# A change to a kernel

A Trainium2 kernel in raw Bass. Each change is traced through the code before it is run; then its result is given, and at the end why.

## The inputs

From the reference program:

~~~python
D_MODEL = 1024
BATCH = 1
SEQ = 256
DEPTH = 1
GRID_W = 64
ATT_HEADS = 8
ATT_KV_HEADS = 2
ATT_HEAD_DIM = 64
ATT_WIDTH = ATT_HEADS * ATT_HEAD_DIM
ATT_KV_WIDTH = ATT_KV_HEADS * ATT_HEAD_DIM
Q_BLOCK = 128
ROPE_THETA = 10000.0
HG_HEADS = 4
HG_DK = 128
HG_DV = 128
HG_WIDTH_K = HG_HEADS * HG_DK
HG_WIDTH_V = HG_HEADS * HG_DV
HG_CHUNK = 64
N_BRANCH = 2
IN_SPLITS = (ATT_WIDTH, ATT_KV_WIDTH, ATT_KV_WIDTH,
             HG_WIDTH_K, HG_WIDTH_K, HG_WIDTH_K, HG_WIDTH_V, HG_WIDTH_V,
             N_BRANCH * D_MODEL)
IN_WIDTH = sum(IN_SPLITS)
PEER_HEADS = 8
PEER_NKEYS = 128
PEER_N_EXPERTS = PEER_NKEYS * PEER_NKEYS
PEER_DKEY = 256
PEER_TOPK = 16
PEER_TOKEN_BLOCK = 128
PLE_DIM = 256
EPS = 1e-6
ATTN_WIDTH = D_MODEL // 2
ATTN_HEAD_DIM = 64
N_ATTN_HEADS = ATTN_WIDTH // ATTN_HEAD_DIM
MLSTM_WIDTH = D_MODEL - ATTN_WIDTH
N_MLSTM_HEADS = 4
MLSTM_HEAD_DIM = MLSTM_WIDTH // N_MLSTM_HEADS
MLSTM_CHUNK = 64
CONV_WIDTH = 4
ATTN_BLOCK = 128
N_MOD = 6
def setup_inputs(seed=0):
    out = dict(first_inputs(seed))
    for name, value in second_inputs(seed + 1).items():
        if name != "x":
            out[name + "_2"] = value
    return out
def setup_inputs(seed=0):
    import zlib
    import numpy as np
    out = dict(_drawn_inputs(seed))
    spreads = {}
    factors = {'norm_mix': 2.936,
     'q_norm': 8.0,
     'k_norm': 8.0,
     'hg_lb_raw': 5.286,
     'hg_out_norm': 3.672,
     'norm_ple': 66.32,
     'g_mix_2': 4.669,
     'b_conv_2': 31.896,
     'b_igate_2': 64.0,
     'q_norm_g_2': 8.0,
     'k_norm_g_2': 8.0,
     'mlstm_norm_g_2': 30.745,
     'g_ffn_2': 12.958,
     'norm_ffn': 3.111}
    for name, (base, spread) in spreads.items():
        noise = np.random.default_rng([zlib.crc32(name.encode()), seed]).standard_normal(out[name].shape)
        drawn = base * np.exp(spread * noise) if base else spread * noise
        out[name] = __import__('jax').numpy.asarray(drawn.astype(out[name].dtype))
    for name, factor in factors.items():
        out[name] = (out[name] * factor).astype(out[name].dtype)
    return out
~~~

## The kernel

This version passes the check below. Parts that the changes do not touch are left out, as marked.

~~~python
from contextlib import ExitStack
import numpy as np
import concourse.bass as bass
from concourse import mybir
F32 = mybir.dt.float32
U32 = mybir.dt.uint32
U8 = mybir.dt.uint8
ALU = mybir.AluOpType
ACT = mybir.ActivationFunctionType
AX = mybir.AxisListType.X
P = 128
S = 256
NB = S // P
D = 1024
KD = D // P
EPS = 1e-6
HD = 64
AH, AKV = 8, 2
GH = 4
LEVELS = 8
PH = 8
TOPK = 16
NKEYS = 128
SLOTS = PH * TOPK
HALF = 8
U_RING, V_RING, DIAG_RING = 8, 8, 8
FF = 2816
FC = FF // P
NEG = -3.0e38
W_SLOTS = 3
TILE = KD * 512
ADA_PARTS = (0, 1, 2, 3, 6, 7, 8, 9, 4, 5, 10, 11)
LATE = 9
EARLY = 6
ADA_AT = {0: 3, 2: 4, 4: 5}
PLE_SCALE, PLE_TURN, PLE_GATE, PLE_ADD = PH + 2, PH + 4, PH + 6, PH + 7
SEARCH_END = 6
GELU_C = 0.7978845608028654
C_ROPE = 0
C_LOGC = C_ROPE + NB * 64
C_TRI = C_LOGC + NB * S
C_IOTA = C_TRI + S
C_IDENT = C_IOTA + TOPK
C_SEL = C_IDENT + P
C_ONE = C_SEL + GH * P
C_END = C_ONE + 1
L_LB = 0
L_CONV = 16
L_CONVB = 48
L_C = 56
L_IF = 64
L_MIX, L_PLE = 66, 74
L_ADA = 82
L_GAIN2 = 114
L_EPS = 130
L_END = 131
def tile_list():
    ada = [(f"ada{i}", KD, 512, "w_ada", 0, 512 * ADA_PARTS[i]) for i in range(12)]
    t, at = [ada[0]], 0
    for n, w in (("q", 512), ("kv", 256), ("hq", 512), ("hf", 512), ("hb", 512), ("hi", 512), ("hg", 512),
                 ("g0", 512), ("g1", 512), ("g2", 512), ("g3", 512)):
        t.append(("in_" + n, KD, w, "w_in", 0, at))
        at += w
    t += ada[1:EARLY]
    t += [("up_att", 4, D, "w_up_att", 0, 0), ("up_hg", 4, D, "w_up_hg", 0, 0)]
    t += [(f"out{i}", KD, 512, "w_out", 0, 512 * i) for i in range(2)]
    t += [(f"peer_q{i}", KD, 512, "peer_wq", 0, 512 * i) for i in range(4)]
    t += [("peer_q0b", KD, 512, "peer_wq", 0, 0), ("ple_proj", 2, D, "ple_proj", 0, 0)]
    t += ada[EARLY:]
    t += [(f"ple{i}", KD, 512, "ple_gate", 0, 512 * i) for i in range(2)]
    t += [("in2_" + n, KD, 512, "w_in_2", 0, 512 * i) for i, n in enumerate(("q", "k", "v", "qm", "km"))]
# ... lines 72 to 77 left out
    t += [(f"down{i}", min(4, FC - 4 * i), D, "w_down", 512 * i, 0) for i in range(6)]
    return t
TILES = tile_list()
TILE_NO = {t[0]: n for n, t in enumerate(TILES)}
def ada_products(i):
    return [(f"ada{i}",)] + ([("ada_col", i - 1)] if i not in (0, 1, EARLY) and i <= 8 else [])
def product_list():
    def turned(n):
        return [(n, b, h) for b in range(NB) for h in range(2)]
    def half(n, b):
        return [(n, b, h) for h in range(2)]
    def rows(n):
        return [(n, b) for b in range(NB)]
    def cols(n, halves=2):
        return [(n, h) for h in range(halves)]
    p = [("ada0",)] + turned("n1T") + [("ada_col", 0)]
    p += rows("in_q") + rows("in_kv") + cols("in_hq") + cols("in_hf") + cols("in_hb")
# ... lines 95 to 103 left out
    for n, lv in enumerate(reversed(range(LEVELS))):
        for i in range(made, ADA_AT.get(n, made)):
            p += ada_products(i)
        made = ADA_AT.get(n, made)
        p += [("g_A", lv, b, d) for d in range(2) for b in (range(NB) if lv < LEVELS - 1 else [0])]
    p += [("g_O", 0), ("g_O", 1)] + ada_products(EARLY - 1)
    p += [("g_OT", 0), ("g_OT", 1), ("ada_col", EARLY - 1)]
    p += [(n, b, h) for b in range(NB) for h in range(2) for n in ("up_att", "up_hg")]
    p += turned("mT") + rows("out0") + rows("out1")
    p += half("n2T", 0) + [("peer_q0", 0), ("peer_q1", 0), ("keys", 0, 0), ("peer_q2", 0), ("keys", 0, 1)]
    p += half("n2T", 1) + [("peer_q3", 0), ("keys", 0, 2), ("keys", 0, 3)]
    p += [("peer_q1", 1), ("peer_q2", 1), ("keys", 1, 1), ("peer_q3", 1), ("keys", 1, 2), ("peer_q0b", 1)]
    p += [("keys", 1, 3), ("keys", 1, 0)]
    p += [("ple_proj", b, h) for b in range(NB) for h in range(2)]
    for i in range(EARLY, 12):
        p += ada_products(i)
    p += half("experts", 0) + half("n3T", 0) + [("ple0", 0), ("ple1", 0)] + half("experts", 1)
    p += half("n4T", 0) + [("in2_q", 0)] + half("n3T", 1) + [("ple0", 1), ("ple1", 1), ("in2_k", 0)]
    p += half("n4T", 1) + [("in2_q", 1), ("in2_k", 1)] + rows("in2_v") + cols("in2_qm") + cols("in2_km")
    p += [("d_qT", b) for b in range(NB)] + [("d_kT", b) for b in range(NB)] + [("in2_if",)] + rows("in2_vm")
    p += [("d_S", b, i, g) for b in range(NB) for i in range(2) for g in range(2)] + rows("in2_og")
    p += [("m_cols",), ("m_M", 0), ("m_M", 1)] + [("m_S", h) for h in range(GH)]
    p += [("d_PT", 0, 0, q) for q in range(2)] + [("d_Y", 0)]
    p += [("d_PT", 1, sb, q) for sb in range(NB) for q in range(2)]
    for b in range(NB):
        p += [("m_num", b), ("m_den", b)]
    p += [("d_Y", 1)]
    p += half("catT", 0) + [("out2_0", 0)] + half("catT", 1) + [("out2_0", 1)] + rows("out2_1") + turned("n5T")
    for i in range(6):
        for n in (f"gate{i}", f"up{i}"):
            p += cols(n, 2 if i < 5 else 1)
    p += [("down", b, h) for b in range(NB) for h in range(2)]
    return p
PLAN = {name: n for n, name in enumerate(product_list())}
def two_blocks(nc, a, out):
    with ExitStack() as ctx:
        def sb(name, cols, dt=F32):
            return ctx.enter_context(nc.sbuf_tensor(name, [P, cols], dt))
        def sem(name):
            return ctx.enter_context(nc.semaphore(name))
        x_t = sb("x_t", NB * D)
        big = sb("big", 30720)
        rows2 = sb("rows2", 2 * D)
        const = sb("const", C_END)
        lmask = sb("lmask", LEVELS * 2 * P, U8)
        gqk = sb("gqk", 10 * HD)
# ... lines 150 to 160 left out
        wring = sb("wring", W_SLOTS * TILE)
        c_rep_t = sb("c_rep", KD * P)
        ps = ctx.enter_context(nc.psum_tensor("ps", [P, 8, 512], F32))
        def at(t, lo, n):
            return t[:, lo:lo + n]
        x = x_t[:, :].rearrange("p (b d) -> p b d", b=NB)
        c_rep = c_rep_t[:, :].rearrange("p (c n) -> p c n", c=KD)
        hT = at(big, 0, KD * S).rearrange("p (c t) -> p c t", c=KD)
        gts = at(big, 2048, 4096).rearrange("p (b n) -> p b n", b=NB)
# ... lines 170 to 176 left out
        AT = at(big, 14848, 2048).rearrange("p (s h t) -> p s h t", s=NB, h=GH)
# ... lines 178 to 181 left out
        R = 20480
# ... lines 183 to 190 left out
        E = [at(big, R, 2048), rows2[:, :]]
        qd = [at(big, R + 2048 + 4096 * i, 2048).rearrange("p (d n) -> p d n", d=2) for i in range(2)]
        kd = [at(big, R + 4096 + 4096 * i, 2048).rearrange("p (d n) -> p d n", d=2) for i in range(2)]
        o_t = at(big, R, 1024).rearrange("p (b n) -> p b n", b=NB)
        o_sq = at(big, R + 1024, 512)
        merged = at(big, R + 2048, 2048).rearrange("p (b n) -> p b n", b=NB)
        tmp = at(big, R + 4096, 512)
        h2T = [at(big, lo, D).rearrange("p (c t) -> p c t", c=KD) for lo in (0, 26624)]
        pqT = [at(big, lo, 2048).rearrange("p (n t) -> p n t", n=16) for lo in (2048, 20480)]
        sc = [at(big, lo, 2048).rearrange("p (n k) -> p n k", n=16) for lo in (6144, 16384)]
        cand = at(big, 18432, 2048).rearrange("p (h i j) -> p h i j", h=PH, i=TOPK)
        hot = at(big, 18432, 2048)
        mod = at(big, 20480, 2 * D).rearrange("p (j d) -> p j d", j=2)
        ada_rows = [at(big, 512 * (i % 4) if 0 < i < EARLY else 22528 + 512 * (i % 2), 512) for i in range(8)]
        subkeys = at(big, 12288, 2 * PH * NKEYS)
        top_v = at(big, 23552, 256).rearrange("p (n k) -> p n k", n=16)
        top_i = at(big, 23808, 256).bitcast(U32).rearrange("p (n k) -> p n k", n=16)
        top_f = at(big, 24064, 256).rearrange("p (h s k) -> p h s k", h=PH, s=2)
        best_v = at(big, 24320, 128).rearrange("p (h k) -> p h k", h=PH)
        best_i = at(big, 24448, 128).bitcast(U32).rearrange("p (h k) -> p h k", h=PH)
        pos_u = at(big, 24576, 256).bitcast(U32).rearrange("p (s n) -> p s n", s=2)
        pos_f = at(big, 24832, 256).rearrange("p (s n) -> p s n", s=2)
        part = at(big, 25088, 256).rearrange("p (s n) -> p s n", s=2)
        two_in = at(big, 25344, 512)
        cut = at(rows2, D, 512)
        two_v = at(big, 25856, 2 * TOPK).rearrange("p (n k) -> p n k", n=2)
# ... lines 217 to 237 left out
        DT1 = at(big, 17408, 512).rearrange("p (h t) -> p h t", h=GH)
        gl = at(big, 17920, 2560).rearrange("p (r t) -> p r t", r=10)
        cat = at(big, 26624, 2048).rearrange("p (b n) -> p b n", b=NB)
        hm_sq = at(big, 17920, 512)
        gT = at(big, 2048, FC * S).rearrange("p (c t) -> p c t", c=FC)
        ff_e = at(big, 7680, 512)
        tmp2 = at(big, 19456, 1024)
        h3T = at(big, 16384, KD * S).rearrange("p (c t) -> p c t", c=KD)
        ident = at(const, C_IDENT, P)
        iota = at(const, C_IOTA, TOPK)
        tri = at(const, C_TRI, S)
        one = at(const, C_ONE, 1)
        eps = at(lane, L_EPS, 1)
        lbs = at(small, 0, 24)
        lb, one_lb = at(small, 24, 8), at(small, 32, 8)
        mx1, sum1 = at(small, 40, 16), at(small, 56, 16)
        g_max, g_sum = at(small, 72, 8), at(small, 80, 8)
        mx2, sum2 = at(small, 88, 16), at(small, 104, 16)
        mcols, emt, den = at(small, 120, 16), at(small, 136, 8), at(small, 144, 8)
        a_dot = at(small, 152, HALF)
        ge = [at(small, 160 + 8 * i, HALF) for i in range(4)]
        w_now = at(small, 192, 2 * HALF)
        c_e, c_s = at(small, 208, 8), at(small, 216, 8)
        modc = at(small, 224, 4 * KD)
        product_done = sem("product_done")
# ... lines 263 to 294 left out
        def bank(name, n=512, lo=0):
            return ps[:, PLAN[name] % 8, lo:lo + n]
        def wait_product(eng, *name):
            eng.wait_ge(product_done, PLAN[name] + 1)
        def wait_moved(eng, *name):
            eng.wait_ge(bank_emptied[PLAN[name] % 8], PLAN[name] // 8 + 1)
        def emptied(*name):
            return bank_emptied[PLAN[name] % 8]
        STATS = [(n, b) for n in ("norm0", "a", "g", "norm1") for b in range(NB)]
        STATS += [("norm2", 0), ("norm3", 0), ("norm2", 1), ("norm3", 1)]
        STATS += [(n, b) for n in ("da", "m", "norm4") for b in range(NB)]
        STAT = [{"a": 10, "g": 4, "da": 16, "m": 4}.get(n, 1) for n, _ in STATS]
        STAT_AT = [sum(STAT[:i]) for i in range(len(STAT))]
        A_STAT, G_STAT, DA_STAT, M_STAT = (STATS.index((n, 0)) for n in ("a", "g", "da", "m"))
        GROUPED = [n for n, w in enumerate(STAT) if w > 1]
        def norm_stat(k, b):
            return STATS.index((f"norm{k}", b))
        def stat(t, n):
            return t[:, STAT_AT[n]:STAT_AT[n] + STAT[n]]
        block = ctx.enter_context(nc.Block())
        @block.sync
        def _(sp):
            sp.dma_start(lane[:, :], a["lane"]).then_inc(lane_landed, 16)
            sp.dma_start(x, a["x"].rearrange("(b p) d -> p b d", p=P)).then_inc(x_landed, 16)
            for n, (name, k, w, src, r0, c0) in enumerate(TILES):
# ... lines 320 to 332 left out
                if n == 0:
                    sp.dma_start(const[:, :], a["const"]).then_inc(const_landed, 16)
                    sp.dma_start(gqk[:, 0:512].rearrange("p (h n) -> p h n", h=AH),
                                 a["q_norm"].partition_broadcast(P).unsqueeze(1).to_broadcast([P, AH, HD]))\
# ... lines 337 to 349 left out
        def _(pe):
            made = [0]
            def reserved(*name):
                n = PLAN[name]
                pe.wait_ge(bank_emptied[n % 8], n // 8)
                return ps[:, n % 8, :]
            def begin(*name):
                n = PLAN[name]
                assert n == made[0], (name, n, made[0])
                made[0] += 1
                if n >= 8:
                    pe.wait_ge(bank_emptied[n % 8], n // 8)
                return ps[:, n % 8, :]
            def tile(name, k, w):
                n = TILE_NO[name]
                pe.wait_ge(tile_landed[n % W_SLOTS], 16 * (n // W_SLOTS + 1))
                slot = n % W_SLOTS * TILE
                return wring[:, slot:slot + k * w].rearrange("p (c n) -> p c n", c=k)
            def turn(name, src, blocks=range(NB)):
                for b in blocks:
                    for h in range(2):
                        o = begin(name, b, h)
                        for c in range(4):
                            last = nc.tensor.transpose(o[:, c * P:(c + 1) * P],
                                                       src[:, b, (4 * h + c) * P:(4 * h + c + 1) * P], ident)
                        last.then_inc(product_done, 1)
            def by_rows(name, lhs, k=KD, w=512, wide=512, blocks=range(NB)):
                wt = tile(name, k, wide)
                for b in blocks:
                    for c0 in range(0, wide, w):
                        o = begin(*((name, b) if wide == w else (name, b, c0 // w)))
                        for c in range(k):
                            last = nc.tensor.matmul(o[:, 0:w], lhs[:, c, b * P:(b + 1) * P], wt[:, c, c0:c0 + w],
                                                    start=(c == 0), stop=(c == k - 1))
                        last.then_inc(product_done, 1)
            def by_cols(name, w=512):
                wt = tile(name, KD, w)
                for h in range(w // 256):
                    o = begin(name, h)
                    for c2 in range(2):
                        for c in range(KD):
                            n0 = (2 * h + c2) * P
                            last = nc.tensor.matmul(o[:, c2 * S:(c2 + 1) * S], wt[:, c, n0:n0 + P], hT[:, c, :],
                                                    start=(c == 0), stop=(c == KD - 1))
                    last.then_inc(product_done, 1)
            def wait_turned(name, blocks=range(NB)):
                for b in blocks:
                    for h in range(2):
                        wait_moved(pe, name, b, h)
            def ada_part(i):
                wt = tile(f"ada{i}", KD, 512)
                o = begin(f"ada{i}")
                for c in range(KD):
                    last = nc.tensor.matmul(o, c_rep[:, c, :], wt[:, c, :], start=(c == 0), stop=(c == KD - 1))
                last.then_inc(product_done, 1)
                if i not in (0, 1, EARLY) and i <= 8:
                    ada_col(i - 1)
            def ada_col(i):
                wait_moved(pe, f"ada{i}")
                o = begin("ada_col", i)
                for n in range(4):
                    last = nc.tensor.matmul(o[:, n:n + 1], ada_rows[i][:, n * P:(n + 1) * P], ident[:, 0:1],
                                            start=True, stop=True)
                last.then_inc(product_done, 1)
            pe.wait_ge(c_ready, 1)
            ada_part(0)
            pe.wait_ge(const_landed, 16)
            pe.wait_ge(h_ready, 2)
            turn("n1T", h_t)
            ada_col(0)
            wait_turned("n1T")
            by_rows("in_q", hT)
            by_rows("in_kv", hT, w=256, wide=256)
            for n in ("in_hq", "in_hf", "in_hb"):
                by_cols(n)
            for n in ("in_hi", "in_hg", "in_g0", "in_g1", "in_g2", "in_g3"):
                by_rows(n, hT)
            pe.wait_ge(a_rot, 2)
            for b in range(NB):
                o = begin("a_qT", b)
                for j in range(4):
                    last = nc.tensor.transpose(o[:, j * P:(j + 1) * P], qn[:, b, j * P:(j + 1) * P], ident)
                last.then_inc(product_done, 1)
            o = begin("a_kT")
            for b in range(NB):
                last = nc.tensor.transpose(o[:, b * P:(b + 1) * P], qn[:, b, 512:640], ident)
            last.then_inc(product_done, 1)
            wait_moved(pe, "a_qT", 0)
            wait_moved(pe, "a_qT", 1)
            wait_moved(pe, "a_kT")
            for b in range(NB):
                for i in range(2):
                    for g in range(AKV):
                        o = begin("a_S", b, i, g)
                        r = slice(g * HD, (g + 1) * HD)
                        for j in range(2):
                            last = nc.tensor.matmul(o[:, j * S:(j + 1) * S], a_qT[r, 2 * i + j, b * P:(b + 1) * P],
                                                    a_kT[r, :], start=True, stop=True)
                        last.then_inc(product_done, 1)
            for b in range(NB):
                pe.wait_ge(a_probs, 8 * b + 8)
                for s_b in range(NB):
                    for q in range(2):
                        o = begin("a_PT", b, s_b, q)
                        for i in range(4):
                            last = nc.tensor.transpose(o[:, i * P:(i + 1) * P],
                                                       a_P[:, b, 4 * q + i, s_b * P:(s_b + 1) * P], ident)
                        last.then_inc(product_done, 1)
                for s_b in range(NB):
# ... lines 459 to 516 left out
            for b in range(NB):
                for h in range(2):
                    for name, lhs, wt in (("up_att", yT, wa), ("up_hg", oT, wh)):
                        o = begin(name, b, h)
                        for c in range(4):
                            last = nc.tensor.matmul(o, lhs[:, c, b * P:(b + 1) * P], wt[:, c, h * 512:(h + 1) * 512],
                                                    start=(c == 0), stop=(c == 3))
                        last.then_inc(product_done, 1)
# ... lines 525 to 529 left out
            def turn_query(b):
                pe.wait_ge(h_ready, 3 + b)
                turn("n2T", h_t, [b])
            def query(name, b):
                wt = tile(name, KD, 512)
                o = begin(name, b)
                for n in range(4):
                    for c in range(KD):
                        last = nc.tensor.matmul(o[:, n * P:(n + 1) * P], wt[:, c, n * P:(n + 1) * P], h2T[b][:, c, :],
                                                start=(c == 0), stop=(c == KD - 1))
                last.then_inc(product_done, 1)
            def score(b, q):
                wait_moved(pe, "peer_q0b" if b and q == 0 else f"peer_q{q}", b)
                o = begin("keys", b, q)
                for i in range(4):
                    n = 4 * q + i
                    last = nc.tensor.matmul(o[:, i * P:(i + 1) * P], pqT[b][:, n, :], subkeys[:, n * P:(n + 1) * P],
                                            start=True, stop=True)
                last.then_inc(product_done, 1)
            turn_query(0)
# ... lines 550 to 562 left out
            query("peer_q2", 1)
            score(1, 1)
            query("peer_q3", 1)
            score(1, 2)
            query("peer_q0b", 1)
            score(1, 3)
            score(1, 0)
            pe.sem_inc(v_free, V_RING)
            pe.wait_ge(pT_landed, 16)
            by_rows("ple_proj", pT, k=2, w=512, wide=D)
            for i in range(EARLY, LATE):
                ada_part(i)
            def experts(head, banks, closing=False):
                for j in range(TOPK):
                    pe.wait_ge(diag_built, head * TOPK + j + 1)
                    pe.wait_ge(v_landed[j % V_RING], (head * (TOPK // V_RING) + j // V_RING + 1) * 16)
                    for h in range(2):
                        last = nc.tensor.matmul(banks[h], diag[:, j % DIAG_RING, :],
                                                v_ring[:, j % V_RING, h * 512:(h + 1) * 512],
                                                start=False, stop=(closing and j == TOPK - 1), skip_group_check=True)
                    last.then_inc(v_free, 1)
            def residual(b, banks):
                for h in range(2):
                    nc.tensor.matmul(banks[h], ident, x[:, b, h * 512:(h + 1) * 512], start=True, stop=False,
                                     skip_group_check=True)
            banks = [reserved("experts", 0, h) for h in range(2)]
            residual(0, banks)
            for i in range(LATE, 12):
                with pe.Fori(0 if i == LATE else i - LATE + 1, i - LATE + 2) as head:
                    experts(head, banks)
                ada_part(i)
            with pe.Fori(12 - LATE + 1, PH - 1) as head:
                experts(head, banks)
            experts(PH - 1, banks, closing=True)
            for h in range(2):
                begin("experts", 0, h)
            pe.wait_ge(v_free, SLOTS + V_RING)
            pe.sem_inc(product_done, 2)
            banks = [reserved("experts", 1, h) for h in range(2)]
            residual(1, banks)
            with pe.Fori(PH, PLE_SCALE) as head:
                experts(head, banks)
            pe.wait_ge(h_ready, 5)
            turn("n3T", h_t, [0])
            with pe.Fori(PLE_SCALE, PLE_TURN) as head:
                experts(head, banks)
# ... lines 609 to 611 left out
            with pe.Fori(PLE_TURN, 2 * PH - 1) as head:
                experts(head, banks)
            experts(2 * PH - 1, banks, closing=True)
            for h in range(2):
                begin("experts", 1, h)
# ... lines 617 to 637 left out
            for name, lo in (("d_qT", 0), ("d_kT", 512)):
                for b in range(NB):
                    o = begin(name, b)
                    for j in range(4):
                        last = nc.tensor.transpose(o[:, j * P:(j + 1) * P], qk2[:, b, lo + j * P:lo + (j + 1) * P],
                                                   ident)
                    last.then_inc(product_done, 1)
            wt = tile("in2_if", KD, 8)
            o = begin("in2_if")
            for g in range(2):
# ... lines 648 to 686 left out
            def probs_turned(b):
                pe.wait_ge(d_probs, 8 * b + 8)
                P2 = (d_P0, d_P1)[b]
                for s_b in range(b + 1):
                    for q in range(2):
                        o = begin("d_PT", b, s_b, q)
                        for i in range(4):
                            last = nc.tensor.transpose(o[:, i * P:(i + 1) * P],
                                                       P2[:, 4 * q + i, s_b * P:(s_b + 1) * P], ident)
                        last.then_inc(product_done, 1)
            def attended(b):
                for s_b in range(b + 1):
                    for q in range(2):
                        wait_moved(pe, "d_PT", b, s_b, q)
                o = begin("d_Y", b)
                for h in range(AH):
                    for s_b in range(b + 1):
                        last = nc.tensor.matmul(o[:, h * HD:(h + 1) * HD], d_PT[:, s_b, h, :],
                                                va[:, s_b, h * HD:(h + 1) * HD], start=(s_b == 0), stop=(s_b == b))
                last.then_inc(product_done, 1)
# ... lines 707 to 711 left out
                def pair(s_b, h):
                    return DT0[:, h, b * P:(b + 1) * P] if s_b == 0 else DT1[:, h, :]
# ... lines 714 to 751 left out
            for i in range(6):
                k = TILES[TILE_NO[f"down{i}"]][1]
                wt = tile(f"down{i}", k, D)
                pe.wait_ge(ff_ready, min(2 * i + 2, FC // 2))
                for n, o in enumerate(outs):
                    b, h = n // 2, n % 2
                    for c in range(k):
                        f = 4 * i + c
                        last = nc.tensor.matmul(o, gT[:, f, b * P:(b + 1) * P], wt[:, c, h * 512:(h + 1) * 512],
                                                start=(f == 0), stop=(f == FC - 1))
                    if i == 5:
# ... lines 763 to 766 left out
        def _(act):
            steps = [0]
            def link(ins):
                steps[0] += 1
                ins.then_inc(act_step, 1)
                act.wait_ge(act_step, steps[0])
            def rsqrt(n):
                act.wait_ge(ms_ready, GROUPED.index(n) + 1)
                link(nc.scalar.activation(stat(lnms, n), stat(ms, n), ACT.Ln))
                nc.scalar.activation(stat(rstd, n), stat(lnms, n), ACT.Exp, scale=-0.5).then_inc(rstd_ready, 1)
            def rms(k, b):
                n = norm_stat(k, b)
                link(nc.scalar.activation(h_t[:, b, :], x[:, b, :], ACT.Square, accum_out=stat(ms, n)))
                link(nc.scalar.activation(stat(lnms, n), stat(ms, n), ACT.Ln, bias=eps, scale=1.0 / D))
                nc.scalar.activation(stat(rstd, n), stat(lnms, n), ACT.Exp, scale=-0.5).then_inc(rstd_ready, 1)
            def move(dst, *name, n=512, src=None):
                wait_product(act, *name)
                nc.scalar.activation(dst, bank(name, n) if src is None else src, ACT.Copy).then_inc(emptied(*name), 1)
            def move_turned(name):
                for b in range(NB):
                    for h in range(2):
                        o = PLAN[(name, b, h)] % 8
                        move(hT[:, 4 * h:4 * h + 4, b * P:(b + 1) * P], name, b, h,
                             src=ps[:, o, :].rearrange("p (c t) -> p c t", c=4))
            def ada_moves(i):
                if i < 8:
                    move(ada_rows[i], f"ada{i}")
                else:
                    move(mod[:, (i - 8) // 2, (i % 2) * 512:(i % 2 + 1) * 512], f"ada{i}")
                if i not in (0, 1, EARLY) and i <= 8:
                    move(modc[:, 4 * i - 4:4 * i], "ada_col", i - 1, n=4)
            act.wait_ge(lane_landed, 16)
            nc.scalar.activation(c_e, lane[:, L_C:L_C + KD], ACT.Tanh, scale=0.5).then_inc(c_exp, 1)
            act.wait_ge(lb_sub, 1)
            nc.scalar.activation(lbs[:, 0:16], lbs[:, 0:16], ACT.Exp).then_inc(lb_exp, 1)
            act.wait_ge(x_landed, 16)
            for b in range(NB):
                rms(0, b)
            move(ada_rows[0], "ada0")
            move(modc[:, 0:4], "ada_col", 0, n=4)
            rsqrt(A_STAT)
            rsqrt(A_STAT + 1)
# ... lines 809 to 817 left out
            for b in range(NB):
                move(hi[:, b, :], "in_hi", b)
            for b in range(NB):
                wait_product(act, "in_hg", b)
# ... lines 822 to 831 left out
            for b in range(NB):
                o = PLAN[("a_qT", b)] % 8
                move(a_qT[:, :, b * P:(b + 1) * P], "a_qT", b, src=ps[:, o, :].rearrange("p (c t) -> p c t", c=4))
            move(a_kT, "a_kT", n=S)
            act.wait_ge(mask_packed, 1)
            for b in range(NB):
# ... lines 838 to 860 left out
            for b in range(NB):
                rsqrt(G_STAT + b)
            ada_moves(EARLY - 1)
            for b in range(NB):
                o = PLAN[("g_OT", b)] % 8
                move(oT[:, :, b * P:(b + 1) * P], "g_OT", b, src=ps[:, o, :].rearrange("p (c t) -> p c t", c=4))
            move(modc[:, 4 * EARLY - 4:4 * EARLY], "ada_col", EARLY - 1, n=4)
            move_turned("mT")
            def query_turned(b):
                for h in range(2):
                    o = PLAN[("n2T", b, h)] % 8
                    move(h2T[b][:, 4 * h:4 * h + 4, :], "n2T", b, h, src=ps[:, o, :].rearrange("p (c t) -> p c t", c=4))
            def query_out(name, b):
                q = int(name[6])
                o = PLAN[(name, b)] % 8
                move(pqT[b][:, 4 * q:4 * q + 4, :], name, b, src=ps[:, o, :].rearrange("p (c t) -> p c t", c=4))
            def scores_out(b, q):
                o = PLAN[("keys", b, q)] % 8
                move(sc[b][:, 4 * q:4 * q + 4, :], "keys", b, q, src=ps[:, o, :].rearrange("p (c t) -> p c t", c=4))
            act.wait_ge(x_whole, 1)
            rms(1, 0)
# ... lines 882 to 898 left out
            query_out("peer_q0b", 1)
            scores_out(1, 3)
            scores_out(1, 0)
            def best(b):
                act.wait_ge(best_ready, b + 1)
                nc.scalar.activation(best_v, best_v, ACT.Exp).then_inc(best_exp, 1)
            for b in range(NB):
                for h in range(2):
                    move(pp[:, b, h * 512:(h + 1) * 512], "ple_proj", b, h)
            best(0)
            for i in range(EARLY, LATE):
                ada_moves(i)
            def spread(head):
                for half in range(2):
                    act.wait_ge(gelu_in, 2 * head + half + 1)
                    nc.scalar.activation(ge[1], ge[0], ACT.Tanh, scale=GELU_C).then_inc(gelu_exp, 1)
                    act.wait_ge(w_ready, 2 * head + half + 1)
                    for j in range(HALF):
                        act.wait_ge(v_free, head * TOPK + half * HALF + j + 1 + V_RING - DIAG_RING)
                        nc.scalar.activation(diag[:, j, :], ident, ACT.Copy,
                                             scale=w_now[:, half * HALF + j:half * HALF + j + 1])\
                          .then_inc(diag_built, 1)
            with act.Fori(0, SEARCH_END) as head:
                spread(head)
            best(1)
            for i in range(LATE, 12):
                ada_moves(i)
            with act.Fori(SEARCH_END, PH) as head:
                spread(head)
            def whole(b):
                for h in range(2):
                    move(x[:, b, h * 512:(h + 1) * 512], "experts", b, h)
                for h in range(2):
                    wait_moved(act, "experts", b, h)
                rms(2, b)
            def ple_tanh(b):
                for i in range(2):
                    wait_product(act, f"ple{i}", b)
                    if b:
                        act.wait_ge(ple_done, i + 1)
                    nc.scalar.activation(tmp2[:, i * 512:(i + 1) * 512], bank((f"ple{i}", b)), ACT.Tanh, scale=0.5)\
                      .then_inc(ple_exp, 1)
# ... lines 941 to 956 left out
            for b in range(NB):
                move(va[:, b, :], "in2_v", b)
            for c in range(2):
                act.wait_ge(conv_done, c + 1)
                nc.scalar.activation(silu_e[:, 4 * c:4 * c + 4, :], qkm[:, 4 * c:4 * c + 4, :], ACT.Tanh, scale=0.5)\
                  .then_inc(conv_exp, 1)
            for name, dst in (("d_qT", d_qT), ("d_kT", d_kT)):
                for b in range(NB):
                    o = PLAN[(name, b)] % 8
                    move(dst[:, :, b * P:(b + 1) * P], name, b, src=ps[:, o, :].rearrange("p (c t) -> p c t", c=4))
            act.wait_ge(m_abs, 1)
            link(nc.scalar.activation(gl[0:GH, 2, :], gl[0:GH, 2, :], ACT.Exp))
            nc.scalar.activation(gl[0:GH, 2, :], gl[0:GH, 2, :], ACT.Ln, bias=1.0).then_inc(m_log, 1)
            for b in range(NB):
                move(vm[:, b, :], "in2_vm", b)
            for b in range(NB):
                P2 = (d_P0, d_P1)[b]
# ... lines 974 to 1008 left out
        def _(pool):
            steps = [0]
            def link(ins):
                steps[0] += 1
                ins.then_inc(pool_step, 1)
                pool.wait_ge(pool_step, steps[0])
            pool.wait_ge(mask_landed, 16)
            nc.gpsimd.tensor_copy(lmask[:, :], lmask_f).then_inc(mask_packed, 1)
            pool.wait_ge(g_scanned, 1)
            nc.gpsimd.tensor_tensor(ksum, kk[:, 0, :], kk[:, 1, :], ALU.add).then_inc(g_ks, 1)
            nc.gpsimd.memset(at(big, 14848, 2048), 0.0).then_inc(g_zeroed, 1)
            wait_product(pool, "a_YT", 1)
            for i in range(2):
                nc.gpsimd.memset(at(big, R + 2048 + 4096 * i, 4096), 0.0).then_inc(g_zeroed, 1)
            wait_moved(pool, "g_O", 0)
            pool.dma_start(gain, a["norm_ffn"].partition_broadcast(P)).then_inc(gain_landed, 16)
            wait_product(pool, "mT", 0, 0)
            pool.dma_start(pT, a["pT"].rearrange("(c p) t -> p c t", p=P)).then_inc(pT_landed, 16)
            pool.wait_ge(indexed, 1)
            wait_product(pool, "keys", 0, 3)
            def copy_idx(g):
                where = g[1] * HALF
                nc.gpsimd.tensor_copy(idx_now[:, g[1] % 4 * HALF:(g[1] % 4 + 1) * HALF],
                                      idx_t[:, bass.ds(g[0] * HALF + where, HALF)]).then_inc(idx_copied, 1)
                pool.wait_ge(idx_copied, g[0] + g[1] + 1)
            def gather(ring, table, j, g, free, landed):
                pool.wait_ge(free, (g[0] + g[1]) * HALF + j + 1)
                pool.sem_inc(slot_granted, 1)
                where = g[1] % 4 * HALF + j
                pool.indirect_dma_start(ring[:, j, :], None, table,
                                        bass.IndirectOffsetOnAxis(idx_now[:, where:where + 1], 0))\
                    .then_inc(landed[j], 16)
            def fetch(first, n, last=False):
                if not last:
                    copy_idx((first, n + 1))
                for j in range(HALF):
                    if not last:
                        gather(u_ring, a["peer_u"], j, (first, n + 1), u_free, u_landed)
                    gather(v_ring, a["peer_v"], j, (first, n), v_free, v_landed)
            copy_idx((0, 0))
            for j in range(HALF):
                gather(u_ring, a["peer_u"], j, (0, 0), u_free, u_landed)
            wait_product(pool, "keys", 1, 0)
            with pool.Fori(0, PH // 2 - 1) as pair:
                for n in range(4):
                    fetch(pair * 4, n)
            for i in range(8):
                wait_moved(pool, "ada_col", i)
            for i in range(8, 12):
                wait_moved(pool, f"ada{i}")
            link(nc.gpsimd.tensor_tensor(modc, modc, lane[:, L_ADA:L_ADA + 4 * KD], ALU.add))
            for j in range(2):
                scale = modc[:, (2 * j + 1) * KD:(2 * j + 2) * KD]
                link(nc.gpsimd.tensor_scalar(scale, scale, 1.0, None, ALU.add))
                link(nc.gpsimd.tensor_tensor(scale, scale, lane[:, L_GAIN2 + j * KD:L_GAIN2 + (j + 1) * KD], ALU.mult))
            pool.sem_inc(modc_ready, 1)
            pool.wait_ge(indexed, NB)
            with pool.Fori(PH // 2 - 1, PH - 1) as pair:
                for n in range(4):
                    fetch(pair * 4, n)
            for n in range(4):
                fetch(4 * (PH - 1), n, last=(n == 3))
            wait_product(pool, "experts", NB - 1, 1)
            for j in range(2):
                pool.dma_start(scratch_row, a["b_ada"][(3 * j + 2) * D:(3 * j + 3) * D].partition_broadcast(P))\
                    .then_inc(row_landed, 16)
                pool.wait_ge(row_landed, 16 * (j + 1))
                last = nc.gpsimd.tensor_tensor(mod[:, j, :], mod[:, j, :], scratch_row, ALU.add)
                if j == 0:
                    link(last)
            last.then_inc(mod_ready, 1)
        @block.vector
        def _(dve):
            steps = [0]
            def link(ins):
                steps[0] += 1
                ins.then_inc(dve_step, 1)
                dve.wait_ge(dve_step, steps[0])
# ... lines 1087 to 1089 left out
            def mean(n, width):
                ts(stat(ms, n), stat(ms, n), 1.0 / width, EPS, ALU.mult, ALU.add).then_inc(ms_ready, 1)
            def group_squares(n, src, sq, groups, width):
                link(tt(sq, src, src, ALU.mult))
                link(nc.vector.tensor_reduce(stat(ms, n), sq.rearrange("p (g n) -> p g n", g=groups), AX, ALU.add))
                mean(n, width)
            def scale(k, b, gain_row=None):
                dve.wait_ge(rstd_ready, norm_stat(k, b) + 1)
                r = stat(rstd, norm_stat(k, b))
                if gain_row is None:
                    ts(h_t[:, b, :], x[:, b, :], r, None, ALU.mult).then_inc(h_ready, 1)
                else:
                    stt(h_t[:, b, :], x[:, b, :], r, gain_row, ALU.mult, ALU.mult).then_inc(h_ready, 1)
            def turned(name, b, to, gain_cols, shift_cols=None):
                for h in range(2):
                    wait_product(dve, name, b, h)
                    dst = to[:, 4 * h:4 * h + 4, b * P:(b + 1) * P]
                    last = tt(dst, heads(bank((name, b, h)), 4),
                              gain_cols[:, 4 * h:4 * h + 4].unsqueeze(2).to_broadcast([P, 4, P]), ALU.mult)
                    if shift_cols is not None:
                        link(last)
                        last = tt(dst, dst, shift_cols[:, 4 * h:4 * h + 4].unsqueeze(2).to_broadcast([P, 4, P]),
                                  ALU.add)
                    last.then_inc(emptied(name, b, h), 1)
            def heads(t, n):
                return t.rearrange("p (h n) -> p h n", h=n)
            def sigmoid(t):
                link(ts(t, t, 1.0, None, ALU.add))
                link(nc.vector.reciprocal(t, t))
# ... lines 1119 to 1121 left out
            link(tt(c_s, c_e, lane[:, L_C:L_C + KD], ALU.mult))
            nc.vector.tensor_copy(c_rep, c_s.unsqueeze(2).to_broadcast([P, KD, P])).then_inc(c_ready, 1)
            r0, r1 = lane[:, L_LB:L_LB + 8], lane[:, L_LB + 8:L_LB + 16]
            link(tt(lbs[:, 16:24], r0, r1, ALU.max))
# ... lines 1126 to 1221 left out
            def masked(mask, dst, *name):
                wait_product(dve, *name)
                nc.vector.copy_predicated(dst, mask.unsqueeze(1).to_broadcast([P, GH, P]), heads(bank(name), GH))\
                  .then_inc(emptied(*name), 1)
            def level_mask(lv, d):
                return lmask[:, (2 * lv + d) * P:(2 * lv + d + 1) * P]
            def differences(n):
                m = 1 << (LEVELS - 1 - n)
                p4 = Pc.rearrange("p d (g s m) -> p (d g) s m", s=2, m=m)
                e4 = E[n % 2].rearrange("p (g s m) -> p g s m", s=2, m=m)
                ref = p4[:, :, 0, m - 1:m].to_broadcast([P, 2 * GH * S // (2 * m), m])
                tt(e4[:, :, 0, :], ref, p4[:, :, 0, :], ALU.subtract)
                tt(e4[:, :, 1, :], p4[:, :, 1, :], ref, ALU.subtract).then_inc(g_diff, 1)
# ... lines 1235 to 1318 left out
            def top16(values, indices, src, spare):
                link(nc.vector.max(values[:, 0:8], src))
                link(nc.vector.match_replace(spare, values[:, 0:8], src, NEG))
                nc.vector.max_index(indices[:, 0:8], values[:, 0:8], src)
                link(nc.vector.max(values[:, 8:16], spare))
                return nc.vector.max_index(indices[:, 8:16], values[:, 8:16], spare)
            def candidates():
                nc.vector.tensor_copy(top_f.rearrange("p h s k -> p (h s k)"), top_i.rearrange("p n k -> p (n k)"))
                v4 = top_v.rearrange("p (h s) k -> p h s k", s=2)
                link(tt(cand, v4[:, :, 0, :].unsqueeze(3).to_broadcast([P, PH, TOPK, TOPK]),
                        v4[:, :, 1, :].unsqueeze(2).to_broadcast([P, PH, TOPK, TOPK]), ALU.add))
# ... lines 1330 to 1374 left out
                def chain(ins, k):
                    ins.then_inc(gelu_step, 1)
                    dve.wait_ge(gelu_step, g * 4 + k)
# ... lines 1378 to 1388 left out
                def chain(ins, k):
                    ins.then_inc(search_step, 1)
                    dve.wait_ge(search_step, piece * 6 + k)
                    dve.sem_inc(search_go, 1)
# ... lines 1393 to 1423 left out
            def ple_add(b):
                for i in range(2):
                    n = (f"ple{i}", b)
                    c = slice(i * 512, (i + 1) * 512)
                    t = tmp2[:, i * 512:(i + 1) * 512]
                    dve.wait_ge(ple_exp, 2 * b + i + 1)
                    dve.sem_inc(emptied(*n), 1)
                    link(stt(t, t, 1.0, pp[:, b, c], ALU.add, ALU.mult))
                    stt(x[:, b, c], t, 0.5, x[:, b, c], ALU.mult, ALU.add).then_inc(ple_done, 1)
                dve.wait_ge(ple_done, 2 * b + 2)
                dve.sem_inc(x_whole, 1)
# ... lines 1435 to 1452 left out
            def qk_out(n, b):
                i = ("in2_q", "in2_k").index(n)
                wait_product(dve, n, b)
                nc.vector.tensor_copy(qk2[:, b, i * 512:(i + 1) * 512], bank((n, b))).then_inc(emptied(n, b), 1)
# ... lines 1457 to 1542 left out
            def attention_out(b):
                s8 = sum2[:, 8 * b:8 * b + 8]
                dve.wait_ge(d_probs, 8 * b + 8)
                link(nc.vector.reciprocal(s8, s8))
                wait_product(dve, "d_Y", b)
                tt(heads(cat[:, b, 0:512], AH), heads(bank(("d_Y", b)), AH), s8.unsqueeze(2).to_broadcast([P, AH, HD]),
                   ALU.mult).then_inc(cat_ready, 1)
                dve.wait_ge(cat_ready, 2 * b + 1)
                dve.sem_inc(emptied("d_Y", b), 1)
# ... lines 1552 to 1565 left out
            def mlstm_out(b):
                hm = cat[:, b, 512:1024]
                dve.wait_ge(rstd_ready, M_STAT + b + 1)
                link(tt(heads(hm, GH), heads(hm, GH), stat(rstd, M_STAT + b).unsqueeze(2).to_broadcast([P, GH, P]),
                        ALU.mult))
                link(stt(hm, hm, 0.5, g_m[:, :], ALU.mult, ALU.mult))
                wait_moved(dve, "in2_og", b)
                stt(hm, ogs[:, b, :], 1.0, hm, ALU.add, ALU.mult).then_inc(cat_ready, 1)
# ... lines 1574 to 1583 left out
            def gated_add(src, gate_row, b, c, t, factor):
                link(stt(t, src, factor, gate_row[:, c], ALU.mult, ALU.mult))
                return tt(x[:, b, c], x[:, b, c], t, ALU.add)
# ... lines 1587 to 1615 left out
            for b in range(NB):
                for h in range(2):
                    wait_product(dve, "down", b, h)
                    if b == 1 and h == 0:
                        dve.wait_ge(x_ready, 1)
                    last = gated_add(bank(("down", b, h)), mod[:, 1, :], b, slice(h * 512, (h + 1) * 512),
                                     tmp2[:, h * 512:(h + 1) * 512], 0.5)
                last.then_inc(x_ready, 1)
def kernel(**inputs):
# ... lines 1625 to 1651 left out
        np.full((P, 1), EPS, np.float32)], axis=1)
    pos = np.arange(S)
    inv = 10000.0 ** (-np.arange(16, dtype=np.float32) / 16)
    ang = np.stack([(pos // 64)[:, None] * inv, (pos % 64)[:, None] * inv], axis=1).astype(np.float32)
    const = np.zeros((P, C_END), np.float32)
    rope = np.stack([np.cos(ang), np.sin(ang)], axis=1).reshape(NB, P, 64)
    const[:, C_ROPE:C_LOGC] = rope.transpose(1, 0, 2).reshape(P, -1)
    back = pos[:, None] - pos[None, :]
    count = sum(((back >= 0) & (back <= w) & (back % d == 0)).astype(int) for w, d in ((128, 1), (512, 4), (2048, 16)))
    logc = np.where(count > 0, np.log(np.maximum(count, 1)), -1e30).astype(np.float32)
    const[:, C_LOGC:C_TRI] = logc.reshape(NB, P, S).transpose(1, 0, 2).reshape(P, -1)
    const[:, C_TRI:C_IOTA] = np.where(pos[None, :] >= np.arange(P)[:, None], 0.0, -1e30)
    const[:, C_IOTA:C_IDENT] = np.arange(TOPK)
    const[:, C_IDENT:C_SEL] = np.eye(P)
    for h in range(GH):
        const[h, C_SEL + h * P:C_SEL + (h + 1) * P] = 1.0
    const[:, C_ONE] = 1.0
    arrays["const"] = const
    lmask = np.zeros((P, LEVELS, 2, P), np.float32)
    s_, t_ = np.arange(P)[:, None], np.arange(P)[None, :]
    for lv in range(LEVELS - 1):
        m = 1 << lv
        same = s_ // (2 * m) == t_ // (2 * m)
        lmask[:, lv, 0] = same & (s_ // m % 2 == 0) & (t_ // m % 2 == 1)
        lmask[:, lv, 1] = same & (s_ // m % 2 == 1) & (t_ // m % 2 == 0)
    lmask[:, LEVELS - 1, 0] = s_ == t_
    arrays["lmask"] = lmask.reshape(P, -1)
    nc = bacc.Bacc("TRN2", target_bir_lowering=False, num_devices=1)
    sent, a = {}, {}
    for name, v in arrays.items():
        v = np.ascontiguousarray(v)
        sent[f"in_{name}"] = v
        a[name] = nc.dram_tensor(f"in_{name}", v.shape, mybir.dt.from_np(v.dtype), kind="ExternalInput").ap()
    out = nc.dram_tensor("out", (S, D), F32, kind="ExternalOutput").ap()
    two_blocks(nc, a, out)
    r = run_bass_kernel_spmd(nc, [sent], core_ids=[0])
    return r.results[0]["out"].reshape(1, S, D)
~~~

## The check

Each version is built for the chip and then run in the instruction-level simulator with its race detector on. The run must end, and the outputs must be finite and agree with the reference within bounds. A version can fail by a data race, a semaphore race, a deadlock, NaN or inf, wrong values, a read of memory that it has not written, or a refusal by the build. The simulator fills memory that was never written with NaN and refuses most reads of bytes that still belong to an earlier tile.

## Change 1, to the kernel above

~~~diff
--- before.py
+++ after.py
@@ -43,7 +43,8 @@
 C_IDENT = C_IOTA + TOPK
 C_SEL = C_IDENT + P
 C_ONE = C_SEL + GH * P
-C_END = C_ONE + 1
+C_GROUP = C_ONE + 1
+C_END = C_GROUP + P
 L_LB = 0
 L_CONV = 16
 L_CONVB = 48
@@ -117,6 +118,7 @@
     p += [("ple_proj", b, h) for b in range(NB) for h in range(2)]
     for i in range(EARLY, 12):
         p += ada_products(i)
+    p += [("ada_row", i) for i in range(8, 12)]
     p += half("experts", 0) + half("n3T", 0) + [("ple0", 0), ("ple1", 0)] + half("experts", 1)
     p += half("n4T", 0) + [("in2_q", 0)] + half("n3T", 1) + [("ple0", 1), ("ple1", 1), ("in2_k", 0)]
     p += half("n4T", 1) + [("in2_q", 1), ("in2_k", 1)] + rows("in2_v") + cols("in2_qm") + cols("in2_km")
@@ -201,6 +203,8 @@
         cand = at(big, 18432, 2048).rearrange("p (h i j) -> p h i j", h=PH, i=TOPK)
         hot = at(big, 18432, 2048)
         mod = at(big, 20480, 2 * D).rearrange("p (j d) -> p j d", j=2)
+        def mod_part(i):
+            return mod[:, (i - 8) // 2, (i % 2) * 512:(i % 2 + 1) * 512]
         ada_rows = [at(big, 512 * (i % 4) if 0 < i < EARLY else 22528 + 512 * (i % 2), 512) for i in range(8)]
         subkeys = at(big, 12288, 2 * PH * NKEYS)
         top_v = at(big, 23552, 256).rearrange("p (n k) -> p n k", n=16)
@@ -247,6 +251,7 @@
         iota = at(const, C_IOTA, TOPK)
         tri = at(const, C_TRI, S)
         one = at(const, C_ONE, 1)
+        group_sum = at(const, C_GROUP, P)
         eps = at(lane, L_EPS, 1)
         lbs = at(small, 0, 24)
         lb, one_lb = at(small, 24, 8), at(small, 32, 8)
@@ -400,7 +405,8 @@
                 wt = tile(f"ada{i}", KD, 512)
                 o = begin(f"ada{i}")
                 for c in range(KD):
-                    last = nc.tensor.matmul(o, c_rep[:, c, :], wt[:, c, :], start=(c == 0), stop=(c == KD - 1))
+                    q = slice(c % 4 * 32, c % 4 * 32 + 32)
+                    last = nc.tensor.matmul(o[q, :], c_rep[:, c, 0:32], wt[:, c, :], start=(c < 4), stop=(c >= 4))
                 last.then_inc(product_done, 1)
                 if i not in (0, 1, EARLY) and i <= 8:
                     ada_col(i - 1)
@@ -408,9 +414,13 @@
                 wait_moved(pe, f"ada{i}")
                 o = begin("ada_col", i)
                 for n in range(4):
-                    last = nc.tensor.matmul(o[:, n:n + 1], ada_rows[i][:, n * P:(n + 1) * P], ident[:, 0:1],
+                    last = nc.tensor.matmul(o[:, n:n + 1], ada_rows[i][:, n * P:(n + 1) * P], group_sum[:, 0:1],
                                             start=True, stop=True)
                 last.then_inc(product_done, 1)
+            def ada_row(i):
+                wait_moved(pe, f"ada{i}")
+                o = begin("ada_row", i)
+                nc.tensor.matmul(o, group_sum, mod_part(i), start=True, stop=True).then_inc(product_done, 1)
             pe.wait_ge(c_ready, 1)
             ada_part(0)
             pe.wait_ge(const_landed, 16)
@@ -593,6 +603,8 @@
                 ada_part(i)
             with pe.Fori(12 - LATE + 1, PH - 1) as head:
                 experts(head, banks)
+            for i in range(8, 12):
+                ada_row(i)
             experts(PH - 1, banks, closing=True)
             for h in range(2):
                 begin("experts", 0, h)
@@ -792,7 +804,7 @@
                 if i < 8:
                     move(ada_rows[i], f"ada{i}")
                 else:
-                    move(mod[:, (i - 8) // 2, (i % 2) * 512:(i % 2 + 1) * 512], f"ada{i}")
+                    move(mod_part(i), f"ada{i}")
                 if i not in (0, 1, EARLY) and i <= 8:
                     move(modc[:, 4 * i - 4:4 * i], "ada_col", i - 1, n=4)
             act.wait_ge(lane_landed, 16)
@@ -925,6 +937,8 @@
                 ada_moves(i)
             with act.Fori(SEARCH_END, PH) as head:
                 spread(head)
+            for i in range(8, 12):
+                move(mod_part(i), "ada_row", i)
             def whole(b):
                 for h in range(2):
                     move(x[:, b, h * 512:(h + 1) * 512], "experts", b, h)
@@ -1054,8 +1068,6 @@
                     fetch(pair * 4, n)
             for i in range(8):
                 wait_moved(pool, "ada_col", i)
-            for i in range(8, 12):
-                wait_moved(pool, f"ada{i}")
             link(nc.gpsimd.tensor_tensor(modc, modc, lane[:, L_ADA:L_ADA + 4 * KD], ALU.add))
             for j in range(2):
                 scale = modc[:, (2 * j + 1) * KD:(2 * j + 2) * KD]
@@ -1069,6 +1081,8 @@
             for n in range(4):
                 fetch(4 * (PH - 1), n, last=(n == 3))
             wait_product(pool, "experts", NB - 1, 1)
+            for i in range(8, 12):
+                wait_moved(pool, "ada_row", i)
             for j in range(2):
                 pool.dma_start(scratch_row, a["b_ada"][(3 * j + 2) * D:(3 * j + 3) * D].partition_broadcast(P))\
                     .then_inc(row_landed, 16)
@@ -1666,6 +1680,7 @@
     for h in range(GH):
         const[h, C_SEL + h * P:C_SEL + (h + 1) * P] = 1.0
     const[:, C_ONE] = 1.0
+    const[0:P:32, C_GROUP:C_END] = 1.0
     arrays["const"] = const
     lmask = np.zeros((P, LEVELS, 2, P), np.float32)
     s_, t_ = np.arange(P)[:, None], np.arange(P)[None, :]
~~~

### Trace

1. The hunks, in order.
 - Constants: `C_GROUP` and P more columns in `const`.
 - Plan: four products `("ada_row", 8..11)` go between `ada_products(11)` and `half("experts", 0)`, so every later index moves by 4.
 - `mod_part(i)` names a 512-column part of `mod`; `group_sum` names the new constant columns.
 - `ada_part`: the 8 matmuls of M=128 become 8 of M=32, writing quadrant `c % 4`, with start for c<4 and stop for c>=4.
 - `ada_col`: the moving column becomes `group_sum[:, 0:1]`. New `ada_row(i)` multiplies `group_sum` with `mod_part(i)`.
 - PE: four `ada_row` calls before `experts(PH - 1, ...)`.
 - ACT: `ada_moves` uses `mod_part`; four moves of `ada_row` follow the last spread loop of block 0.
 - Pool: the waits on `ada8..11` go; waits on `ada_row` come before the bias add on `mod`.
 - Host: rows 0, 32, 64, 96 of the `C_GROUP` columns become 1.

2. Constants. C_LOGC=128, C_TRI=640, C_IOTA=896, C_IDENT=912, C_SEL=1040, C_ONE=1552, so C_GROUP=1553 and C_END=1681. The host array uses `C_END` as its width, so the shapes of `sp.dma_start(const[:, :], a["const"])` agree. Growth is 512 bytes per partition. Printed tensors: x_t 2048, big 30720, rows2 2048, const 1681, lmask 512 words' worth, gqk 640, wring 12288 and c_rep 1024 make 50961 words, or 203844 bytes. Against about 208 KiB, about 9,000 bytes remain for the allocations left out (lines 150 to 160). That total cannot be formed; the space question stays open.

3. Is the split `ada_part` sound? For c=0, `o[0:32]` takes start; c=4 writes the same quadrant with start=False. c=3 writes `o[96:128]`, c=7 closes it. The Trainium skill's PSUM page says a first matmul clears bits over the bank times the quadrants written, and that groups in different quadrants of a bank are independent. The start at c=1 therefore leaves quadrant 0's bits alone. Output starts are 0/32/64/96, legal column tiles. All four tiles use the full K=128, so no two row tiles differ. Each row of quadrant q holds x_q + x_{q+4}, where x_c is chunk c's product. Whether the group check accepts four open groups in one bank without `skip_group_check` is not shown; they are on disjoint partitions.

4. Is the sum over quadrants right? `ada_col` computes `ada_rows[i].T @ group_sum[:, 0:1]`, whose ones at rows 0, 32, 64, 96 add each quadrant once. `ada_row` computes `group_sum.T @ mod_part(i)`, which gives the full sum on all 128 output rows. `c_rep[:, c, 0:32]` is replicated along its columns, so 32 columns suffice. The first `ada_col(0)` comes after `pe.wait_ge(const_landed, 16)`. Values close.

5. Plan indices. Let n0 = PLAN of `ada6`. `ada_products(6)` gives only ada6, since i is EARLY. `ada_products(7)` gives ada7 and ada_col 6. `ada_products(8)` gives ada8 and ada_col 7. 9, 10 and 11 give one each.
 - n0: ada6; n0+1: ada7; n0+2: ada_col 6; n0+3: ada8; n0+4: ada_col 7; n0+5: ada9; n0+6: ada10; n0+7: ada11.
 - Before the change: experts 0 at n0+8, n0+9, in the banks of ada6 and ada7.
 - After: ada_row 8..11 at n0+8..n0+11, and experts 0 at n0+12, n0+13, in the banks of ada_col 7 and ada9.

6. The `begin` order on PE: ada9, ada10, ada11 in the loop, then ada_row 8..11, then `begin("experts", 0, h)` after the closing head. This is the plan's order, so the assertion `n == made[0]` holds. The build does not stop there.

7. Does the experts' reservation still hold, given that it is made early? PE runs:
 `for i in range(EARLY, LATE): ada_part(i)` → ada6, ada7, ada_col 6, ada8, ada_col 7 are issued (through n0+4).
 `banks = [reserved("experts", 0, h) for h in range(2)]` comes next, each with `pe.wait_ge(bank_emptied[n % 8], n // 8)`.
 - h=0: n = n0+12, the wait value is (n0+4)//8 + 1. That is exactly `wait_moved("ada_col", 7)`. ACT does this move in `ada_moves(8)`, before its spread loops, so it passes.
 - h=1: n = n0+13, the wait value is (n0+5)//8 + 1, on bank (n0+5)%8. That is exactly `wait_moved("ada9")`.

8. Who can supply that last increment? Only the emptying of product n0+5 = ada9, as each product's emptying raises its bank once. The move is ACT's `ada_moves(9)`, which begins with `wait_product(act, "ada9")`: product_done >= n0+6. PE issues ada9 in `for i in range(LATE, 12): ... ada_part(i)`, after the reservation and after the first `experts(head, banks)`. PE cannot pass its own wait to get there. So PE waits for a product that it has yet to make.

9. Can a later product supply it? Products of that bank after ada9 are n0+13 and beyond, all made later on PE. Earlier ones were counted already. `pe.sem_inc(product_done, 2)` is behind the same wait. None helps.

10. State of the others then. ACT has done ada_moves(6..8) and enters `act.Fori(0, SEARCH_END)`. With `v_free` at 8 from `pe.sem_inc(v_free, V_RING)`, the first half needs v_free up to 8 and can be built. The second half needs `v_free` >= 9, which only `experts` on PE raises. ACT stops, short of `ada_moves(9)`. Pool's second V gathers need v_free >= 9 too and stop. The cycle is closed on every schedule. Without the wait, experts and ada9 would share a bank, but the wait fires first.

11. Remaining places. `ada_row` at n0+8..n0+11 would wait on ada6, ada7, ada_col 6 and ada8, all emptied early. Experts 1 lands at n0+18, n0+19, after ada_row 10 and 11 in those banks, whose moves come after ACT's spread of head 7; both closing heads precede that reservation. No second cycle there. ACT's rewrite of `mod_part(i)` waits for the ada_row product, so PE's read is complete. Pool's removed waits guarded only `mod`, now guarded by `wait_moved(pool, "ada_row", i)` before the add. These close.

12. Weighing. The reservation of `("experts", 0, 1)` needs ada9's bank emptied while ada9 is issued only later on the same engine. This follows from printed lines alone and holds on every schedule. The open possibilities that could come earlier are a build refusal over space (step 2) or an error over the interleaved groups (step 3); neither is shown. The forecast is a deadlock at the experts' reservation in block 0.

Verdict before the run: it deadlocks (chance of passing: 2 in 100).

### Result

The version deadlocked.

~~~text
DeadlockException: Deadlock detected!
simulate(): machine quiescent with 26 timeline(s) still parked — deadlock:
  core 0 I-128: parked on SemWait { wait: SyncWait { sync_type: semaphore, id: 100, ant_name: Some("product_done"), wait_mode: sem_ge_imm, wait_value: Some(143), wait_reg: None }, receive_overhead_ns: 0 }
  core 0 I-1418: parked on SemWait { wait: SyncWait { sync_type: semaphore, id: 107, ant_name: Some("bank_emptied6"), wait_mode: sem_ge_imm, wait_value: Some(18), wait_reg: None }, receive_overhead_ns: 29 }
  core 0 I-3672: parked on SemWait { wait: SyncWait { sync_type: semaphore, id: 173, ant_name: Some("v_free"), wait_mode: sem_ge_reg, wait_value: None, wait_reg: Some("Activation_tmp_3669") }, receive_overhead_ns: 8 }
  core 0 I-4371: parked on SemWait { wait: SyncWait { sync_type: semaphore, id: 173, ant_name: Some("v_free"), wait_mode: sem_ge_reg, wait_value: None, wait_reg: Some("Pool_tmp_4241") }, receive_overhead_ns: 8 }
  core 0 I-6147: parked on SemWait { wait: SyncWait { sync_type: semaphore, id: 157, ant_name: Some("u_landed1"), wait_mode: sem_ge_reg, wait_value: None, wait_reg: Some("DVE_tmp_6142") }, receive_overhead_ns: 7 }
[cut]
~~~

## Trying a fix

Steps 7 to 10 found this: PE's `bank_emptied6` >= 18 is step 7's second reservation, and `product_done` >= 143 is `ada9`. `experts` 0 must precede the `ada_row` products in plan and issue: nine banks cannot be held among eight. That order restores its early-emptied banks.

~~~diff
--- before.py
+++ after.py
@@ -119,6 +119,6 @@
     for i in range(EARLY, 12):
         p += ada_products(i)
-    p += [("ada_row", i) for i in range(8, 12)]
-    p += half("experts", 0) + half("n3T", 0) + [("ple0", 0), ("ple1", 0)] + half("experts", 1)
+    p += half("experts", 0) + [("ada_row", i) for i in range(8, 12)]
+    p += half("n3T", 0) + [("ple0", 0), ("ple1", 0)] + half("experts", 1)
     p += half("n4T", 0) + [("in2_q", 0)] + half("n3T", 1) + [("ple0", 1), ("ple1", 1), ("in2_k", 0)]
     p += half("n4T", 1) + [("in2_q", 1), ("in2_k", 1)] + rows("in2_v") + cols("in2_qm") + cols("in2_km")
@@ -604,6 +604,4 @@
             with pe.Fori(12 - LATE + 1, PH - 1) as head:
                 experts(head, banks)
-            for i in range(8, 12):
-                ada_row(i)
             experts(PH - 1, banks, closing=True)
             for h in range(2):
@@ -611,4 +609,6 @@
             pe.wait_ge(v_free, SLOTS + V_RING)
             pe.sem_inc(product_done, 2)
+            for i in range(8, 12):
+                ada_row(i)
             banks = [reserved("experts", 1, h) for h in range(2)]
             residual(1, banks)
~~~

The first reservations now need `ada6` and `ada7` emptied, which ACT does before its spread loops. The second ones need `ada_row` 8 and 9, moved once ACT has finished block 0's spreads; their products are issued before that wait. The plan order matches the `begin` order. Later banks still shift by four, as in the change; a fixed bank or a second fault in the left-out lines is the remaining risk, and looks small. Chance of passing: 88 in 100.

The patched version passed the check.

The passing run confirms that the circular wait is gone and that the later banks, shifted by four, work; the patched version was not run on a chip. The patch cures the fault, giving up only the `ada_row` products' place ahead of block 0's closing head. "must precede" is false: `ada_row(8)` alone, planned, issued and emptied between `ada_col` 7 and `ada9`, ahead of ACT's spreads, would also leave `experts` 0 on early-emptied banks. "nine banks cannot be held among eight" is no reason either: from `ada9` to the second `experts` 0 product there are nine products, but `ada_row(i)` waits for `ada{i}` to be moved, so nine banks are never in use at once. What closes the cycle is that the reservation is made before `ada9` is issued.

## Why change 1 failed

The code's own rule decides the case: `reserved` waits until the product eight places earlier in the plan has been emptied, so that product has to be issued before the reservation. Before the change the experts took the banks of `ada6` and `ada7`, both moved before ACT's spread loops. A chip would hang too, because PE waits for its own later instruction.

The trace in hindsight. The forecast of a deadlock was right, and steps 7, 8 and 10 decided it.

The result settles the doubts of steps 2 and 3: the build accepted the space, and the run got past the four open accumulation groups before it deadlocked. Step 2's space total rested on left-out allocations.

Step 11 is wrong to say that both closing heads precede the block 1 reservation: block 0's does, while `experts(2 * PH - 1, banks, closing=True)` comes after it. Its finding does not need the second one. Step 11's finding of no second cycle was not reached in the failing run. The patched version does not test it as it stands: there the block 1 reservation waits for `ada_row` 8 and 9 instead of 10 and 11. That order passed.

To carry over. When products are added to a plan that assigns banks by index modulo 8, recompute the product eight places before every bank that is reserved ahead of its place, and check that this predecessor is issued before the reservation in engine order, and that its emptying depends on nothing that comes after the reservation.
